# A change to a kernel

A Trainium2 kernel in raw Bass. Each change is traced through the code before it is run; then its result is given, and at the end why.

## The inputs

From the reference program:

~~~python
D_MODEL = 1024
BATCH = 1
SEQ = 512
DEPTH = 1
DEC_BATCH = 8
DEC_SEQ = 4
PAST_LEN = 2048
PAGE_SIZE = 128
ATT_HEADS = 8
ATT_KV_HEADS = 2
ATT_HEAD_DIM = 64
ATT_GROUP = ATT_HEADS // ATT_KV_HEADS
WINDOW = 128
ROPE_THETA = 10000.0
DN_HEADS = 4
DN_HEAD_DIM = 128
CONV_WIDTH = 4
DN_CHUNK = 64
MEM_LEN = 256
X_HEADS = 4
X_HEAD_DIM = D_MODEL // X_HEADS
N_KEYS = 128
N_EXPERTS = N_KEYS * N_KEYS
PEER_HEADS = 8
PEER_QDIM = 256
PEER_TOPK = 16
PEER_BLOCK = 128
LN_EPS = 1e-5
RMS_EPS = 1e-6
NEG_INF = -1e30
DEEPNORM_ALPHA = (2 * DEPTH) ** 0.25
DEEPNORM_BETA = (8 * DEPTH) ** -0.25
ATT_Q = ATT_HEADS * ATT_HEAD_DIM
ATT_KV = ATT_KV_HEADS * ATT_HEAD_DIM
DN_W = DN_HEADS * DN_HEAD_DIM
MIX_WIDTH = ATT_Q + DN_W
CONV_CH = 3 * DN_W
IN_SIZES = (ATT_Q, ATT_KV, ATT_KV, CONV_CH, DN_HEADS, DN_HEADS, DN_W)
IN_SPLITS = tuple(int(s) for s in np.cumsum(IN_SIZES)[:-1])
kernel_name = 'hymba_swa_gdn_peer_step'
~~~

The reference program's inputs, by name, type and shape:

~~~text
x_prompt: float32 [1, 512, 1024]
x_sample: float32 [8, 4, 1024]
cache_swa_k: float32 [1, 8, 128, 2, 64]
cache_swa_v: float32 [1, 8, 128, 2, 64]
state_dn: float32 [1, 8, 4, 128, 128]
state_dn_conv: float32 [1, 8, 3, 1536]
cache_mem_k: float32 [1, 8, 256, 4, 256]
cache_mem_v: float32 [1, 8, 256, 4, 256]
mem_prompt: float32 [1, 256, 1024]
w_in: float32 [1, 1024, 2824]
w_conv: float32 [1, 4, 1536]
dn_a_log: float32 [1, 4]
dn_dt_bias: float32 [1, 4]
dn_norm_g: float32 [1, 128]
attn_sinks: float32 [1, 8]
w_o: float32 [1, 1024, 1024]
ln1_g: float32 [1, 1024]
ln1_b: float32 [1, 1024]
w_cq: float32 [1, 1024, 1024]
w_ck: float32 [1, 1024, 1024]
w_cv: float32 [1, 1024, 1024]
w_co: float32 [1, 1024, 1024]
ln2_g: float32 [1, 1024]
ln2_b: float32 [1, 1024]
w_pq: float32 [1, 1024, 8, 256]
peer_keys1: float32 [1, 128, 128]
peer_keys2: float32 [1, 128, 128]
peer_u: float32 [1, 16384, 1024]
peer_v: float32 [1, 16384, 1024]
ln3_g: float32 [1, 1024]
ln3_b: float32 [1, 1024]
~~~

## The kernel

This version passes the check below. Parts that the changes do not touch are left out, as marked.

~~~python
from contextlib import ExitStack
import concourse.bass as bass
from concourse import mybir
F32 = mybir.dt.float32
F32R = mybir.dt.float32r
U32 = mybir.dt.uint32
ALU = mybir.AluOpType
ACT = mybir.ActivationFunctionType
AX = mybir.AxisListType.X
P = 128
D = 1024
KD = D // P
SEQ = 512
NB, NL = 8, 4
SAMP = NB * NL
TOK = SEQ + SAMP
HALF = TOK // 2
NT = 5
ROWS = [P, P, P, P, SAMP]
ALPHA = 2.0 ** 0.25
HD = 64
DNH, DK = 4, 128
MEM = 256
XH = 4
NK = 128
PH, TOPK = 8, 16
LN_EPS, RMS_EPS = 1e-5, 1e-6
NEG = -1e30
C_Q, C_K, C_V, C_CONV, C_B, C_Z = 0, 512, 640, 768, 2304, 2312
CONV = 1536
CCH = CONV // P
PADW = 3 + SEQ + NB * 7
LEVELS = 7
# ... lines 34 to 38 left out
K_ID = _cols(P)
K_SWA = _cols(2 * P)
K_SMP = _cols(P + SAMP)
K_UT = _cols(P)
K_ONE = _cols(P)
K_UTS = _cols(SAMP)
K_ONES = _cols(SAMP)
K_LEV = _cols(LEVELS * P)
K_BM = _cols(NB * SAMP)
K_BR = _cols(NB)
K_IOTA = _cols(NK)
K_COS = _cols(NT * 32)
K_SIN = _cols(NT * 32)
K_HEAD = _cols(P)
K_N = _at
ARENA = 53136
A_CST = 0
A_X = A_CST + K_N
A_XT = A_X + NT * D
A_FREE = A_XT + KD * TOK
# ... lines 59 to 90 left out
    def __init__(self, nc, dram):
        self.nc, self.dram = nc, dram
class Steps:
    def __init__(self, sem):
        self.sem, self.n = sem, 0
    def on(self, eng):
        self.eng = eng
        return self
    def __call__(self, ins):
        self.n += 1
        ins.then_inc(self.sem, 1)
        self.eng.wait_ge(self.sem, self.n)
def words(c, at, *shape, rows=P):
    n = 1
# ... lines 105 to 114 left out
def cst(c, at, n, rows=P):
    return c.tensors[0][0:rows, A_CST + at:A_CST + at + n]
def over(ap, axis, shape):
    return ap.unsqueeze(axis).broadcast_to(shape)
def bank(c, i, n=512, rows=P):
    return c.ps[0:rows, 512 * i:512 * i + n]
def tile_cols(n):
    return slice(P * n, P * n + ROWS[n])
A_HA = A_FREE
A_HD = A_HA + NT * 768
A_SIL = A_HD + NT * 520
A_NEWC = A_SIL + CCH * TOK
A_CS = A_NEWC + CCH * 27
A_CW = A_CS + CONV
A_RING = A_CW + CCH * 28
A_HC = A_RING + 4 * KD * 520
assert A_HC + CCH * PADW <= ARENA
PIECES = [(C_CONV, 512), (C_CONV + 512, 512), (C_CONV + 1024, 512), (C_B, 520), (C_Q, 512), (C_K, 256)]
# ... lines 133 to 168 left out
        def _(sp):
            sp.dma_start(cst(c, 0, K_N), d.consts).then_inc(consts_in, 16)
            for n in range(NT):
                src = d.x_prompt[0, P * n:P * n + P] if n < 4 else d.x_sample.rearrange("b l d -> (b l) d")
                sp.dma_start(xa[0:ROWS[n], n], src).then_inc(x_in[n], 16)
            sp.dma_start(cs[0:24], d.state_dn_conv[0].rearrange("b j c -> (b j) c")).then_inc(state_in, 16)
            sp.dma_start(cs[24:28], d.w_conv[0]).then_inc(state_in, 16)
            for p, (c0, w) in enumerate(PIECES):
                if p >= 4:
                    sp.wait_ge(group_done, last[p - 4] + 1)
                src = d.w_in[0].rearrange("(k p) c -> p k c", p=P)[:, :, c0:c0 + w]
                sp.dma_start(ring[:, p % 4, :, 0:w], src).then_inc(piece_in[p % 4], 16)
        @block.tensor
        def _(pe):
            pe.wait_ge(consts_in, 16)
            for g, item in enumerate(plan):
                if g >= 8:
                    pe.wait_ge(evacuated, g - 7)
                kind, p = item[0], item[1]
                if p is not None and first[p] == g:
                    pe.wait_ge(piece_in[p % 4], 16 * (p // 4 + 1))
                if p == 0 and first[p] == g:
                    pe.wait_ge(evacuated, 2 * NT)
                if kind == "x":
                    n, h = item[2:]
                    r = ROWS[n]
                    if h == 0:
                        pe.wait_ge(x_in[n], 16)
                    for j in range(4):
                        k = 4 * h + j
                        ins = pe.transpose(bank(c, g % 8)[:, r * j:r * j + r], xa[0:r, n, P * k:P * k + P], ident[0:r, 0:r])
                elif kind == "state":
                    pe.wait_ge(state_in, 32)
                    for j in range(CCH):
                        ins = pe.transpose(bank(c, g % 8)[:, 28 * j:28 * j + 28], cs[:, P * j:P * j + P], ident[0:28, 0:28])
                elif kind == "conv":
                    ch, h = item[2:]
                    j = ch % 4
                    for k in range(KD):
                        ins = pe.matmul(bank(c, g % 8, HALF), ring[:, p % 4, k, P * j:P * j + P],
                                        xt[:, k, HALF * h:HALF * h + HALF], start=(k == 0), stop=(k == KD - 1))
                else:
                    n, c0, w = item[2:5]
                    for k in range(KD):
                        ins = pe.matmul(bank(c, g % 8, w, ROWS[n]), xt[:, k, tile_cols(n)], ring[:, p % 4, k, c0:c0 + w],
                                        start=(k == 0), stop=(k == KD - 1))
                ins.then_inc(group_done, 1)
        @block.scalar
        def _(act):
            def silu(ch):
                act.wait_ge(conv_done, ch + 1)
                act.activation(sil[:, ch], sil[:, ch], ACT.Silu).then_inc(sil_done, 1)
            for g, item in enumerate(plan):
                act.wait_ge(group_done, g + 1)
                kind = item[0]
                src = bank(c, g % 8)
                if kind == "x":
                    n, h = item[2:]
                    r = ROWS[n]
                    ins = act.copy(xt[:, 4 * h:4 * h + 4, tile_cols(n)], src[:, 0:4 * r].rearrange("p (k t) -> p k t", k=4))
                elif kind == "state":
                    ins = act.copy(cw[:], src[:, 0:CCH * 28].rearrange("p (c j) -> p c j", j=28))
                elif kind == "conv":
                    ch, h = item[2:]
                    if h == 0:
                        ins = act.copy(hc[:, ch, 3:3 + HALF], src[:, 0:HALF])
                    else:
                        act.copy(hc[:, ch, 3 + HALF:3 + SEQ], src[:, 0:SEQ - HALF])
                        ins = act.copy(hcs[:, ch, :, 3:7], src[:, SEQ - HALF:HALF].rearrange("p (b l) -> p b l", l=NL))
                else:
                    n, c0, w, what = item[2:]
                    dst = {"b": hd[:, n, 0:8], "z": hd[:, n, 8:520], "q": ha[:, n, 0:512], "kv": ha[:, n, 512:768]}[what]
                    if what in "bz" and n == 4:
                        act.wait_ge(pads, 1)
                    ins = act.copy(dst[0:ROWS[n]], src[0:ROWS[n], 0:w])
                ins.then_inc(evacuated, 1)
                if kind == "conv" and item[3] == 1 and item[2] >= 1:
                    silu(item[2] - 1)
            silu(CCH - 1)
        @block.vector
        def _(v):
            step = c.dve_step.on(v)
            v.memset(hc[:, :, 0:3], 0.0)
            v.memset(hd[:, 4, :], 0.0).then_inc(pads, 1)
            v.wait_ge(evacuated, state_group + 1)
            v.wait_ge(pads, 1)
            for j in range(CCH):
                ins = v.tensor_copy(hcs[:, j, :, 0:3], cw[:, j, 0:24].rearrange("p (b j) -> p b j", j=3))
            step(ins)
            for ch in range(CCH):
                v.wait_ge(evacuated, conv_group[ch] + 1)
                yp = sil[:, ch, 0:SEQ]
                ys = sil[:, ch, SEQ:TOK].rearrange("p (b l) -> p b l", l=NL)
                for j in range(4):
                    w = cw[:, ch, 24 + j:25 + j]
                    if j == 0:
                        v.tensor_scalar(yp, hc[:, ch, 0:SEQ], w, None, ALU.mult)
                        ins = v.tensor_scalar(ys, hcs[:, ch, :, 0:NL], w, None, ALU.mult)
                    else:
                        v.scalar_tensor_tensor(yp, hc[:, ch, j:j + SEQ], w, yp, ALU.mult, ALU.add)
                        ins = v.scalar_tensor_tensor(ys, hcs[:, ch, :, j:j + NL], w, ys, ALU.mult, ALU.add)
                    if j < 3:
                        step(ins)
                ins.then_inc(conv_done, 1)
                v.tensor_copy(newc[:, ch, 0:3], hc[:, ch, SEQ:SEQ + 3])
                ins = v.tensor_copy(newc[:, ch, 3:27].rearrange("p (b j) -> p b j", j=3), hcs[:, ch, :, 4:7])
            step(ins)
A_CT = A_SIL + CCH * TOK + CCH * 27
A_MIX = A_CT + NT * CONV
A_SWA = A_MIX + NT * D
A_QR = A_SWA
A_QT = A_QR + NT * 640
A_SM = A_QT + 5 * TOK
A_PT = A_SM + 2 * 1024
A_KC = A_PT + 1024
A_VC = A_KC + NB * P
A_KCT = A_VC + NB * P
A_QM = A_KCT + NB * P
A_NCO = A_QM + NB * P
A_RT = A_SM
# ... lines 289 to 325 left out
        def _(sp):
            sp.dma_start(sink, d.attn_sinks[0].partition_broadcast(P)).then_inc(sink_in, 16)
            for j in range(4):
                sp.dma_start(sink_rows[SAMP * j:SAMP * j + SAMP], d.attn_sinks[0, j:8:4].partition_broadcast(SAMP),
                             allow_slow_non_contiguous=True).then_inc(sink_in, 16)
            sp.dma_start(kc[:], d.cache_swa_k[0].rearrange("b w h d -> w b (h d)")).then_inc(cache_in, 16)
            sp.dma_start(vc[:], d.cache_swa_v[0].rearrange("b w h d -> w b (h d)")).then_inc(cache_in, 16)
            sp.wait_ge(turned_out, 3)
            sp.dma_start(d.dn_conv_prompt[0, 0], nco[0:3]).then_inc(stored, 16)
            sp.dma_start(d.dn_conv_sample[0].rearrange("b j c -> (b j) c"), nco[3:27]).then_inc(stored, 16)
            sp.wait_ge(rotated, NT)
            flat = "b w h d -> b w (h d)"
            sp.dma_start(d.swa_k_prompt[0, 0].rearrange("w h d -> w (h d)"), qr[:, 3, 512:640]).then_inc(stored, 16)
            sp.dma_start(d.swa_v_prompt[0, 0].rearrange("w h d -> w (h d)"), ha[:, 3, 640:768]).then_inc(stored, 16)
            for b in range(NB):
                sp.dma_start(d.swa_k_sample[0].rearrange(flat)[b, P - NL:P], qr[NL * b:NL * b + NL, 4, 512:640]).then_inc(stored, 16)
                sp.dma_start(d.swa_v_sample[0].rearrange(flat)[b, P - NL:P], ha[NL * b:NL * b + NL, 4, 640:768]).then_inc(stored, 16)
            sp.wait_ge(cache_in, 32)
            sp.dma_start(d.swa_k_sample[0, :, 0:P - NL].rearrange("b w h d -> w b (h d)"), kc[NL:P]).then_inc(stored, 16)
            sp.dma_start(d.swa_v_sample[0, :, 0:P - NL].rearrange("b w h d -> w b (h d)"), vc[NL:P]).then_inc(stored, 16)
            sp.wait_ge(stored, 16 * (4 + 2 * NB + 2))
# ... lines 347 to 550 left out
UW = 4 * 4 * P + 4 * SAMP
A_QT2 = A_HA
A_S = A_QT2 + 2 * 3 * 512
A_NG = A_S + 512
A_S0 = A_SIL
A_AM = A_S0 + NB * 512
A_VN = A_AM + 1024
A_GB = A_VN + 512
A_QE = A_GB + 512
assert A_QE + 512 <= A_CT
A_T = A_MIX + NT * D
A_TT, A_AT, A_M1, A_QET, A_QK = (A_T + UW * i for i in range(1, 6))
A_X1 = A_T + 6 * UW
A_WM = A_X1 + 1024
# ... lines 565 to 587 left out
    def unit(base, n, rows=P):
        r = ROWS[n]
        return words(c, base + 512 * n, 4, r, rows=rows)
    def mask(k_prompt, k_sample, n):
        return cst(c, k_prompt, P) if n < 4 else cst(c, k_sample, SAMP, SAMP)
# ... lines 593 to 613 left out
        def _(sp):
            sp.dma_start(alog, d.dn_a_log[0].partition_broadcast(P)).then_inc(params_in, 16)
            sp.dma_start(dtb, d.dn_dt_bias[0].partition_broadcast(P)).then_inc(params_in, 16)
            sp.dma_start(ng, d.dn_norm_g[0].partition_broadcast(P)).then_inc(params_in, 16)
            sp.dma_start(s_s[:].rearrange("p b h v -> p (b h) v"), d.state_dn[0].rearrange("b h k v -> k (b h) v")).then_inc(states_in, 16)
            sp.wait_ge(s_new, 4)
            sp.dma_start(d.dn_state_prompt[0, 0].rearrange("h k v -> k h v"), s_p).then_inc(stored, 16)
            sp.wait_ge(s_new, 8)
            sp.dma_start(d.dn_state_sample[0].rearrange("b h k v -> k (b h) v"), s_s[:].rearrange("p b h v -> p (b h) v")).then_inc(stored, 16)
            sp.wait_ge(stored, 32)
# ... lines 624 to 916 left out
class LayerNorm:
# ... lines 918 to 921 left out
    SIZE = NT * 14
# ... lines 923 to 957 left out
L_G = A_FREE
R0 = L_G + 2 * D
R1, R2 = R0 + KD * D, R0 + 2 * KD * D
L_MEMT = R0 + 3 * KD * D
L_MEM = L_MEMT + KD * MEM
L_MKT = L_MEM + 2 * D
L_MV = L_MKT + KD * MEM
L_Q = L_MV + 2 * D
L_S = L_Q + KD * TOK
# ... lines 967 to 975 left out
def emptied(plan, g, engine):
    return sum(1 for item in plan[:g + 1] if item[-1] == engine)
# ... lines 978 to 994 left out
        def _(sp):
            sp.dma_start(mem, d.mem_prompt[0].rearrange("(m p) c -> p m c", p=P)).then_inc(mem_in, 16)
            sp.dma_start(w_o, d.w_o[0].rearrange(rows, p=P)).then_inc(wo_in, 16)
            ln.load(sp, d.ln1_g, d.ln1_b)
            sp.dma_start(w_ck, d.w_ck[0].rearrange(rows, p=P)).then_inc(wck_in, 16)
            sp.wait_ge(by_act, emptied(plan, last["mix"], "act"))
            sp.dma_start(w_cv, d.w_cv[0].rearrange(rows, p=P)).then_inc(wcv_in, 16)
            sp.wait_ge(done, last["mk"] + 1)
            sp.dma_start(w_ck, d.w_cq[0].rearrange(rows, p=P)).then_inc(c.wcq_in, 16)
            sp.wait_ge(done, last["mv"] + 1)
            sp.dma_start(w_cv, d.w_co[0].rearrange(rows, p=P)).then_inc(c.wco_in, 16)
            sp.wait_ge(by_act, emptied(plan, last["mv"], "act"))
            sp.dma_start(d.mem_k_prompt[0, 0].rearrange("(m p) h c -> p m (h c)", p=P), mk).then_inc(stored, 16)
            sp.dma_start(d.mem_v_prompt[0, 0].rearrange("(m p) h c -> p m (h c)", p=P), mv).then_inc(stored, 16)
            sp.wait_ge(stored, 32)
        @block.tensor
        def _(pe):
            for g, (kind, n, h, _) in enumerate(plan):
                if g >= 8:
                    who = plan[g - 8][-1]
                    pe.wait_ge(by_act if who == "act" else by_dve, emptied(plan, g - 8, who))
                o = bank(c, g % 8)
                if kind == "mix":
                    r = ROWS[n]
                    for j in range(4):
                        k = 4 * h + j
                        ins = pe.transpose(o[:, r * j:r * j + r], mix[0:r, n, P * k:P * k + P], ident[0:r, 0:r])
                elif kind == "mem":
                    pe.wait_ge(mem_in, 16)
                    for j in range(4):
                        k = 4 * h + j
                        ins = pe.transpose(o[:, P * j:P * j + P], mem[:, n, P * k:P * k + P], ident)
                elif kind == "out":
                    if (n, h) == (0, 0):
                        pe.wait_ge(wo_in, 16)
                        pe.wait_ge(by_act, emptied(plan, last["mix"], "act"))
                    for k in range(KD):
                        ins = pe.matmul(o[0:ROWS[n]], xt[:, k, tile_cols(n)], w_o[:, k, 512 * h:512 * h + 512], start=(k == 0), stop=(k == KD - 1))
                elif kind in ("mk", "mv"):
                    if (n, h) == (0, 0):
                        pe.wait_ge(wck_in if kind == "mk" else wcv_in, 16)
                        pe.wait_ge(by_act, emptied(plan, last["mem"], "act"))
                    w = w_ck if kind == "mk" else w_cv
                    for k in range(KD):
                        ins = pe.matmul(o, memt[:, k, P * n:P * n + P], w[:, k, 512 * h:512 * h + 512], start=(k == 0), stop=(k == KD - 1))
                elif kind == "mkt":
                    pe.wait_ge(by_act, emptied(plan, last["mk"], "act"))
                    for j in range(4):
                        k = 4 * h + j
                        ins = pe.transpose(o[:, P * j:P * j + P], mk[:, n, P * k:P * k + P], ident)
                else:
                    if h == 0:
                        pe.wait_ge(ln.normed, n + 1)
                    ins = turn_x(pe, c, n, h, g % 8)
                ins.then_inc(done, 1)
        @block.scalar
        def _(act):
            for g, (kind, n, h, who) in enumerate(plan):
                if who != "act":
                    if h:
                        ln.root(act, n)
                    continue
                act.wait_ge(done, g + 1)
                src = bank(c, g % 8)
                if kind == "mix":
                    r = ROWS[n]
                    cols = tile_cols(n)
                    ins = act.copy(xt[:, 4 * h:4 * h + 4, cols], src[:, 0:4 * r].rearrange("p (k t) -> p k t", k=4))
                elif kind in ("mem", "mkt"):
                    dst = memt if kind == "mem" else mkt
                    ins = act.copy(dst[:, 4 * h:4 * h + 4, P * n:P * n + P], src.rearrange("p (k t) -> p k t", k=4))
                elif kind in ("mk", "mv"):
                    ins = act.copy((mk if kind == "mk" else mv)[:, n, 512 * h:512 * h + 512], src)
                else:
                    ins = keep_turned_x(act, c, n, h, g % 8)
                ins.then_inc(by_act, 1)
        @block.vector
        def _(v):
            step = c.dve_step.on(v)
            for n in range(NT + 1):
                if n < NT:
                    r = ROWS[n]
                    for h in range(2):
                        g = plan.index(("out", n, h, "dve"))
                        v.wait_ge(done, g + 1)
                        x = xa[0:r, n, 512 * h:512 * h + 512]
                        ins = v.scalar_tensor_tensor(x, x, ALPHA, bank(c, g % 8, 512, r), ALU.mult, ALU.add)
                        ins.then_inc(by_dve, 1)
                    v.wait_ge(by_dve, 2 * n + 2)
                    ln.statistics(v, step, n)
                if n:
                    ln.finish(v, step, n - 1)
X_PT = R0
X_P = X_PT + XH * 2 * TOK
X_K, X_V = R1, R1 + 2 * 2 * D
X_KT = L_MEMT
X_QM = L_G
# ... lines 1092 to 1114 left out
        def _(sp):
            sp.wait_ge(q_done, 16)
            for b in range(NB):
                if b >= 2:
                    sp.wait_ge(k_used, b - 1)
                sp.dma_start(ks[:, b % 2].rearrange("p (m c) -> p m c", m=2), d.cache_mem_k[0, b].rearrange("(m p) h c -> p m (h c)", p=P)).then_inc(k_in[b % 2], 16)
                if b < 2:
                    sp.dma_start(vs[:, b].rearrange("p (m c) -> p m c", m=2), d.cache_mem_v[0, b].rearrange("(m p) h c -> p m (h c)", p=P)).then_inc(v_in[b], 16)
            sp.wait_ge(k_used, NB)
            ln.load(sp, d.ln2_g, d.ln2_b)
            for b in range(2, NB):
                sp.wait_ge(v_used, b - 1)
                sp.dma_start(vs[:, b % 2].rearrange("p (m c) -> p m c", m=2), d.cache_mem_v[0, b].rearrange("(m p) h c -> p m (h c)", p=P)).then_inc(v_in[b % 2], 16)
# ... lines 1128 to 1263 left out
        def _(v):
            step = c.dve_step.on(v)
            def maxima(n, b0):
                r = ROWS[n]
                if n < 4:
                    v.wait_ge(scored, n + 1)
                for i in range(2):
                    ins = v.tensor_reduce(mx[0:r, n, 2 * i:2 * i + 2], bank(c, b0 + i, 512, r).rearrange("p (h m) -> p h m", h=2), AX, ALU.max)
                step(ins)
                v.tensor_scalar(mx[0:r, n], mx[0:r, n], -scale, None, ALU.mult).then_inc(max_set, 1)
            def divide(n):
                r = ROWS[n]
                v.wait_ge(expd, n + 1)
                step(v.reciprocal(sums[0:r, n], sums[0:r, n]))
                x = pr[0:r, n % 2]
                v.tensor_tensor(x, x, over(sums[0:r, n], 2, [r, XH, MEM]), ALU.mult).then_inc(prob_set, 1)
            v.wait_ge(q_out, 16)
            bm = cst(c, K_BM, NB * SAMP).rearrange("p (b t) -> p b t", b=NB)
            v.tensor_tensor(qm[:], over(q[:, :, SEQ:TOK], 1, [P, NB, KD, SAMP]), over(bm, 2, [P, NB, KD, SAMP]), ALU.mult).then_inc(qm_set, 1)
            for n in range(5):
                if n < 4:
                    maxima(n, 2 * (n % 2))
                if n:
                    divide(n - 1)
            for b in range(NB):
                v.wait_ge(k_turned, b + 1)
                if b >= 2:
                    v.wait_ge(k_used, b - 1)
                dst = kt[:, b % 2].rearrange("p (c m t) -> p c m t", c=KD, m=2)
                for e in range(2):
                    ins = v.tensor_copy(dst[:, 4 * e:4 * e + 4, 1], bank(c, 2 + e).rearrange("p (c t) -> p c t", c=4))
                ins.then_inc(k_out_dve, 1)
            v.wait_ge(k_used, NB)
            maxima(4, 6)
            divide(4)
            for n in range(NT + 1):
                if n < NT:
                    r = ROWS[n]
                    for h in range(2):
                        v.wait_ge(od, 2 * n + h + 1)
                        x = xa[0:r, n, 512 * h:512 * h + 512]
                        v.scalar_tensor_tensor(x, x, ALPHA, bank(c, 4 + 2 * (n % 2) + h, 512, r), ALU.mult, ALU.add).then_inc(resid, 1)
                    v.wait_ge(resid, 2 * n + 2)
                    ln.statistics(v, step, n)
                if n:
                    ln.finish(v, step, n - 1)
HI, LO = 0, 1
def plain(ap):
    return ap.bitcast(F32)
def passes3(pe, out, weights, moving, start=True, stop=True):
    last = len(weights) - 1
    for k, (w, m) in enumerate(zip(weights, moving)):
        pe.matmul(out, w[HI], m[HI], start=start and k == 0, stop=False)
        pe.matmul(out, w[HI], m[LO], start=False, stop=False)
        ins = pe.matmul(out, w[LO], m[HI], start=False, stop=stop and k == last)
    return ins
F_SC = A_FREE
F_SC_END = F_SC + NT * 16 * NK
F_W = F_SC_END
F_Q = F_W + 4 * KD * 2 * NK
F_KEY = F_Q + 2 * 2 * TOK
F_END = F_KEY + 4 * NK
LOWEST = -3e38
def phase_scores(c):
    nc, d = c.nc, c.dram
    xt, xr = words(c, A_XT, KD, TOK), shaped(c.xr[:, :], 2, KD, TOK)
    w, wr = words(c, F_W, 4, KD, 2 * NK), shaped(c.wr[:, :], 2, 2, KD, 2 * NK)
    q, key, keyt = words(c, F_Q, 2, 2, TOK), words(c, F_KEY, 2, NK), words(c, F_KEY + 2 * NK, 2, NK)
    sc = words(c, F_SC, NT, 16, NK)
    ident = cst(c, K_ID, P)
    s = c.sem
    w_in, key_in = [s(f"w_pq_in{h}") for h in range(4)], s("peer_keys_in")
    keys_turned, keys_out = s("keys_turned"), s("keys_turned_out")
    x_hi, x_lo, w_hi, w_lo = s("x2_high_set"), s("x2_low_set"), s("w_pq_high_set"), s("w_pq_low_set")
    q_done, q_out, scored, score_out = s("peer_q_done"), s("peer_q_out"), s("peer_scored"), s("peer_scores_out")
    PAIRS = 3
    with nc.Block(no_gpsimd_drain=True) as block:
        @block.sync
        def _(sp):
            for h in range(PH):
                if h >= 4:
                    sp.wait_ge(w_lo, h - 3)
                sp.dma_start(w[:, h % 4], d.w_pq[0, :, h].rearrange("(k p) c -> p k c", p=P)).then_inc(w_in[h % 4], 16)
                if h == 0:
                    sp.dma_start(key[:, 0], d.peer_keys1[0]).then_inc(key_in, 16)
                    sp.dma_start(key[:, 1], d.peer_keys2[0]).then_inc(key_in, 16)
        @block.tensor
        def _(pe):
            pe.wait_ge(key_in, 32)
            for i in range(2):
                ins = pe.transpose(bank(c, 7)[:, NK * i:NK * i + NK], key[:, i], ident)
            ins.then_inc(keys_turned, 1)
            pe.wait_ge(x_lo, KD)
            def queries(h):
                pe.wait_ge(w_lo, h + 1)
                for i in range(4):
                    g = 4 * h + i
                    ch, half = i // 2, i % 2
                    if g >= 4:
                        pe.wait_ge(q_out, g - 3)
                    cols = slice(HALF * half, HALF * half + HALF)
                    ins = passes3(pe, bank(c, i, HALF), [[wr[:, h % 2, x, k, NK * ch:NK * ch + NK] for x in (HI, LO)] for k in range(KD)],
                                  [[xr[:, x, k, cols] for x in (HI, LO)] for k in range(KD)])
                    ins.then_inc(q_done, 1)
            def scores(h):
                pe.wait_ge(q_out, 4 * h + 4)
                if h == 0:
                    pe.wait_ge(keys_out, 1)
                for i in range(PAIRS):
                    if h:
                        pe.wait_ge(score_out, PAIRS * h - PAIRS + i + 1)
                    for n in range(2 * i, min(2 * i + 2, NT)):
                        for j in range(2):
                            o = bank(c, 4 + i, 512, ROWS[n])[:, 256 * (n % 2) + NK * j:256 * (n % 2) + NK * j + NK]
                            ins = pe.matmul(o, q[:, h % 2, j, tile_cols(n)], keyt[:, j], start=True, stop=True)
                    ins.then_inc(scored, 1)
            for h in range(PH + 1):
                if h < PH:
                    queries(h)
                if h:
                    scores(h - 1)
        @block.scalar
        def _(act):
            for k in range(KD):
                act.copy(xr[:, HI, k], xt[:, k]).then_inc(x_hi, 1)
            act.wait_ge(keys_turned, 1)
            act.copy(keyt[:], bank(c, 7, 2 * NK).rearrange("p (i k) -> p i k", i=2)).then_inc(keys_out, 1)
            def split(h):
                act.wait_ge(w_in[h % 4], 16 * (h // 4 + 1))
                if h >= 2:
                    act.wait_ge(q_done, 4 * h - 4)
                act.copy(wr[:, h % 2, HI], w[:, h % 4]).then_inc(w_hi, 1)
            split(0)
            for h in range(PH):
                if h + 1 < PH:
                    split(h + 1)
                for i in range(4):
                    act.wait_ge(q_done, 4 * h + i + 1)
                    if h >= 2 and i == 0:
                        act.wait_ge(scored, PAIRS * (h - 1))
                    act.copy(q[:, h % 2, i // 2, HALF * (i % 2):HALF * (i % 2) + HALF], bank(c, i, HALF)).then_inc(q_out, 1)
        @block.vector
        def _(v):
            for k in range(KD):
                v.wait_ge(x_hi, k + 1)
                v.tensor_tensor(xr[:, LO, k], xt[:, k], plain(xr[:, HI, k]), ALU.subtract).then_inc(x_lo, 1)
            def split(h):
                v.wait_ge(w_hi, h + 1)
                v.tensor_tensor(wr[:, h % 2, LO], w[:, h % 4], plain(wr[:, h % 2, HI]), ALU.subtract).then_inc(w_lo, 1)
            split(0)
            for h in range(PH):
                if h + 1 < PH:
                    split(h + 1)
                for i in range(PAIRS):
                    v.wait_ge(scored, PAIRS * h + i + 1)
                    if i < 2:
                        ins = v.tensor_copy(sc[:, 2 * i:2 * i + 2, 2 * h:2 * h + 2], bank(c, 4 + i).rearrange("p (n j k) -> p n j k", n=2, j=2))
                    else:
                        ins = v.tensor_copy(sc[0:SAMP, 4, 2 * h:2 * h + 2], bank(c, 6, 256, SAMP).rearrange("p (j k) -> p j k", j=2))
                    ins.then_inc(score_out, 1)
TG = 32
NTG = TOK // TG
UG = 2
NQ = NK // UG
QG = TG // 4
BEFORE = NQ - 2 * NTG
H_U = F_SC_END
H_UT = H_U + 2 * UG * D
H_G = H_UT + 2 * D
H_C = H_G + 2 * UG * TOK
H_E = H_C + PH * 256
H_V = H_E + PH * 256
H_B = H_V + 3 * 256
H_K = H_B + 6 * 128
H_T = H_K + NT * 3 * 128
H_END = H_T + 3 * TOK
F_HOT = F_SC
F_GST = (F_HOT + 4 * 2 * 4 * P, H_C)
assert F_GST[0] + NK * TG <= F_SC_END and NK * TG == 2 * PH * 256
def after(eng, sem, n):
    if not isinstance(n, int) or n > 0:
        eng.wait_ge(sem, n)
def looped(eng, first, stop, last, body):
    for i in range(first):
        body(i, i % 2)
    with eng.Fori(first, stop - 1, 2) as i:
        body(i, first % 2)
        body(i + 1, (first + 1) % 2)
    for i in range(stop, last):
        body(i, i % 2)
def loads(i, slot):
    return 16 * (i // 2 + 1) if isinstance(i, int) else (i - slot) * 8 + 16
def phase_hidden(c):
    nc, d = c.nc, c.dram
    xr = shaped(c.xr[:, :], 2, KD, TOK)
    sc = words(c, F_SC, NT, 16, NK)
    u, ut, hid = words(c, H_U, 2, UG, D), words(c, H_UT, 2, KD, P), words(c, H_G, 2, UG, TOK)
    utr = shaped(c.utr[:, :], 2, 2, KD, P)
    best, where, wheref = words(c, H_V, 16, 16), words(c, H_V + 256, 256).bitcast(U32), words(c, H_V + 512, 16, 16)
    where = where.rearrange("p (g k) -> p g k", g=16)
    cand, hot16 = words(c, H_C, PH, 256), words(c, H_E, PH, 256)
    row = [words(c, H_B + 128 * i, 128) for i in range(6)]
    top, pair, hi, lo, hif, lof = row[0], row[1].bitcast(U32), row[2].bitcast(U32), row[3].bitcast(U32), row[4], row[5]
    kept, kt = words(c, H_K, NT, 3, 128), words(c, H_T, 3, TOK)
    hot, gst = words(c, F_HOT, 4, 2, 4 * P), [words(c, a, NK, TG) for a in F_GST]
    ident, iota, one_head = cst(c, K_ID, P), cst(c, K_IOTA, NK), cst(c, K_HEAD, P)
    s = c.sem
    u_in, hid_stored, gates_stored = ([s(f"{x}{i}") for i in range(2)] for x in ("expert_u_in", "hidden_stored", "gates_stored"))
    turned, ut_kept, ut_low, hid_done, gelu_done = (s("expert_" + x) for x in ("u_turned", "u_kept", "u_low_set", "hidden_done", "gelu_done"))
    picked, pairs_turned, pairs_out, exps, sums, gates_set = (s("peer_" + x) for x in (
        "tile_picked", "pairs_turned", "pairs_turned_out", "gate_exps", "gate_sums", "gates_set"))
    hot_set, made, gkept = s("one_hots_set"), s("gates_made"), s("gates_kept")
    u_rows = d.peer_u[0].rearrange("(b a) d -> a b d", a=P)
    def engine_program(eng, group, between, tokens):
        looped(eng, 2, BEFORE, BEFORE, lambda q, slot: [group(q, slot, b) for b in range(UG)])
        between()
        def body(tg, slot):
            for j in range(2 * UG):
                group(BEFORE + tg * 2 + j // UG, j // UG, j % UG)
                tokens(tg, slot, j)
        looped(eng, 1, NTG - 2, NTG, body)
    with nc.Block(no_gpsimd_drain=True) as block:
        @block.sync
        def _(sp):
            def group(q, slot, b):
                if b == 0:
                    after(sp, turned, (q - 1) * (2 * UG))
                    sp.dma_start(u[:, slot], u_rows[:, bass.ds(q * UG, UG)]).then_inc(u_in[slot], 16)
                else:
                    if not isinstance(q, int) or q > 0:
                        store(q - 1, 1 - slot)
            def store(q, slot):
                sp.wait_ge(gelu_done, q * (2 * UG) + 2 * UG)
                sp.dma_start(c.hidden_dram[:, bass.ds(q * UG, UG)], hid[:, slot]).then_inc(hid_stored[slot], 16)
            def store_gates(tg, slot):
                sp.wait_ge(gkept, tg * QG + QG)
                sp.dma_start(c.gates_dram[:, bass.ds(tg, 1)].rearrange("p g k t -> p (g k) t"), gst[slot]).then_inc(gates_stored[slot], 16)
            def tokens(tg, slot, j):
                if j == 1 and (not isinstance(tg, int) or tg > 0):
                    store_gates(tg - 1, 1 - slot)
            engine_program(sp, group, lambda: None, tokens)
            store(NQ - 1, (NQ - 1) % 2)
            store_gates(NTG - 1, (NTG - 1) % 2)
            for i in range(2):
                sp.wait_ge(hid_stored[i], 16 * (NQ // 2))
                sp.wait_ge(gates_stored[i], 16 * ((NTG + 1 - i) // 2))
        @block.tensor
        def _(pe):
            def turn(n, slot, b):
                for h in range(2):
                    after(pe, ut_kept, 2 * n - 1 + h)
                    for j in range(4):
                        k = 4 * h + j
                        ins = pe.transpose(bank(c, h)[:, P * j:P * j + P], u[:, slot, b, P * k:P * k + P], ident)
                    ins.then_inc(turned, 1)
            def hidden(n, b):
                pe.wait_ge(ut_kept, 2 * n + 2)
                for h in range(2):
                    cols = slice(HALF * h, HALF * h + HALF)
                    after(pe, gelu_done, 2 * n - 1 + h)
                    for k in range(KD):
                        pe.matmul(bank(c, 2 + h, HALF), utr[:, b, HI, k], xr[:, HI, k, cols], start=(k == 0), stop=False)
                        pe.matmul(bank(c, 2 + h, HALF), utr[:, b, HI, k], xr[:, LO, k, cols], start=False, stop=False)
                pe.wait_ge(ut_low, 2 * n + 2)
                for h in range(2):
                    for k in range(KD):
                        ins = pe.matmul(bank(c, 2 + h, HALF), utr[:, b, LO, k], xr[:, HI, k, HALF * h:HALF * h + HALF], start=False, stop=(k == KD - 1))
                    ins.then_inc(hid_done, 1)
            def group(q, slot, b):
                n = q * UG + b
                if b == 0:
                    turn(n + 1, slot, 1)
                elif not isinstance(q, int) or q + 1 < NQ:
                    pe.wait_ge(u_in[1 - slot], loads(q + 1, 1 - slot))
                    turn(n + 1, 1 - slot, 0)
                hidden(n, b)
            def between():
                for n in range(NT):
                    r = ROWS[n]
                    pe.wait_ge(picked, n + 1)
                    if n >= 2:
                        pe.wait_ge(pairs_out, n - 1)
                    for i in range(3):
                        ins = pe.transpose(bank(c, 4 + n % 2)[:, r * i:r * i + r], kept[0:r, n, i], ident[0:r, 0:r])
                    ins.then_inc(pairs_turned, 1)
                pe.wait_ge(exps, 1)
                for h in range(2):
                    ins = pe.matmul(bank(c, 6 + h, HALF), one_head, kt[:, 2, HALF * h:HALF * h + HALF], start=True, stop=True)
                ins.then_inc(sums, 1)
            def tokens(tg, slot, j):
                if isinstance(tg, int) and tg == 0 and j == 0:
                    pe.wait_ge(gates_set, 1)
                for i in range(2 * j, 2 * j + 2):
                    g = tg * QG + i
                    pe.wait_ge(hot_set, g + 1)
                    after(pe, gkept, g - 3)
                    for t in range(4):
                        ins = pe.matmul(bank(c, 4 + i % 4)[:, P * t:P * t + P], hot[:, i % 4, 1, P * t:P * t + P], hot[:, i % 4, 0, P * t:P * t + P], start=True, stop=True)
                    ins.then_inc(made, 1)
            pe.wait_ge(u_in[0], 16)
            turn(0, 0, 0)
            engine_program(pe, group, between, tokens)
        @block.scalar
        def _(act):
            def keep(n, b):
                after(act, ut_low, 2 * n - 2)
                after(act, hid_done, 2 * n - 2)
                for h in range(2):
                    act.wait_ge(turned, 2 * n + 1 + h)
                    src = bank(c, h).rearrange("p (k a) -> p k a", k=4)
                    act.copy(utr[:, b, HI, 4 * h:4 * h + 4], src)
                    act.copy(ut[:, b, 4 * h:4 * h + 4], src).then_inc(ut_kept, 1)
            def group(q, slot, b):
                n = q * UG + b
                if b == 0 or not isinstance(q, int) or q + 1 < NQ:
                    keep(n + 1, 1 - b)
                if b == 0:
                    after(act, hid_stored[slot], loads(q, slot) - 16)
                for h in range(2):
                    act.wait_ge(hid_done, 2 * n + 1 + h)
                    act.activation(hid[:, slot, b, HALF * h:HALF * h + HALF], bank(c, 2 + h, HALF), ACT.Gelu_apprx_tanh).then_inc(gelu_done, 1)
            def between():
                for n in range(NT):
                    r = ROWS[n]
                    act.wait_ge(pairs_turned, n + 1)
                    act.copy(kt[:, :, tile_cols(n)], bank(c, 4 + n % 2, 3 * r).rearrange("p (i t) -> p i t", i=3)).then_inc(pairs_out, 1)
                act.wait_ge(pairs_out, NT)
                act.activation(kt[:, 2], kt[:, 2], ACT.Exp).then_inc(exps, 1)
            def tokens(tg, slot, j):
                if j == 0:
                    after(act, gates_stored[slot], loads(tg, slot) - 16)
                for i in range(2 * j, 2 * j + 2):
                    act.wait_ge(made, tg * QG + (i + 1))
                    act.copy(gst[slot][:, :, 4 * i:4 * i + 4].rearrange("p k t -> p t k"), bank(c, 4 + i % 4).rearrange("p (t k) -> p t k", t=4)).then_inc(gkept, 1)
            keep(0, 0)
            engine_program(act, group, between, tokens)
        @block.gpsimd
        def _(pool):
            def split(n, b):
                for h in range(2):
                    k = slice(4 * h, 4 * h + 4)
                    pool.wait_ge(ut_kept, 2 * n + 1 + h)
                    pool.tensor_tensor(utr[:, b, LO, k], ut[:, b, k], plain(utr[:, b, HI, k]), ALU.subtract).then_inc(ut_low, 1)
            def group(q, slot, b):
                if b == 0 or not isinstance(q, int) or q + 1 < NQ:
                    split(q * UG + (b + 1), 1 - b)
            split(0, 0)
            engine_program(pool, group, lambda: None, lambda tg, slot, j: None)
        @block.vector
        def _(v):
            step = c.dve_step.on(v)
            def best16(values, vals, idx, groups):
                for half in range(2):
                    k = slice(8 * half, 8 * half + 8)
                    for g in range(groups):
                        ins = v.max(vals(g)[:, k], values(g))
                    step(ins)
                    for g in range(groups):
                        ins = v.max_index(idx(g)[:, k], vals(g)[:, k], values(g))
                    step(ins)
                    if half == 0:
                        for g in range(groups):
                            ins = v.match_replace(values(g), vals(g)[:, k], values(g), LOWEST)
                        step(ins)
            for n in range(NT):
                r = ROWS[n]
                best16(lambda g: sc[0:r, n, g], lambda g: best[0:r, g], lambda g: where[0:r, g], 16)
                v.tensor_copy(wheref[0:r], where[0:r])
                b2 = best[0:r].rearrange("p (h s) k -> p s h k", s=2)
                c3 = cand[0:r].rearrange("p h (i j) -> p h i j", i=16)
                step(v.tensor_tensor(c3, over(b2[:, 0], 3, [r, PH, 16, 16]), over(b2[:, 1], 2, [r, PH, 16, 16]), ALU.add))
                t3, p3 = (x[0:r].rearrange("p (h k) -> p h k", h=PH) for x in (top, pair))
                best16(lambda g: cand[0:r, g], lambda g: t3[:, g], lambda g: p3[:, g], PH)
                v.tensor_scalar(hi[0:r], pair[0:r], 4, None, ALU.logical_shift_right)
                step(v.tensor_scalar(lo[0:r], pair[0:r], 15, None, ALU.bitwise_and))
                v.tensor_tensor(kept[0:r, n, 2].rearrange("p (h k) -> p h k", h=PH), t3, over(t3[:, :, 0], 2, [r, PH, 16]), ALU.subtract)
                v.tensor_copy(hif[0:r], hi[0:r])
                step(v.tensor_copy(lof[0:r], lo[0:r]))
                for i, x in enumerate((hif, lof)):
                    h3 = hot16[0:r].rearrange("p h (k j) -> p (h k) j", j=16)
                    h4 = hot16[0:r].rearrange("p h (k j) -> p h k j", j=16)
                    keys = wheref[0:r].rearrange("p (h s) k -> p s h k", s=2)[:, i]
                    step(v.tensor_tensor(h3, over(x[0:r], 2, [r, 128, 16]), over(iota[0:r, 0:16], 1, [r, 128, 16]), ALU.is_equal))
                    step(v.tensor_tensor(h4, h4, over(keys, 2, [r, PH, 16, 16]), ALU.mult))
                    ins = v.tensor_reduce(kept[0:r, n, i], h3, AX, ALU.add)
                    if i == 0:
                        step(ins)
                ins.then_inc(picked, 1)
                v.wait_ge(picked, n + 1)
            v.wait_ge(sums, 1)
            for h in range(2):
                cols = slice(HALF * h, HALF * h + HALF)
                step(v.reciprocal(cand[:, 0:2].rearrange("p a b -> p (a b)")[:, 0:HALF], bank(c, 6 + h, HALF)))
                ins = v.tensor_tensor(kt[:, 2, cols], kt[:, 2, cols], cand[:, 0:2].rearrange("p a b -> p (a b)")[:, 0:HALF], ALU.mult)
                if h == 0:
                    step(ins)
            ins.then_inc(gates_set, 1)
            v.wait_ge(gates_set, 1)
            def body(tg, slot):
                for j in range(QG):
                    after(v, made, tg * QG + (j - 3))
                    for t in range(4):
                        col = tg * TG + (4 * j + t)
                        v.tensor_scalar(hot[:, j % 4, 1, P * t:P * t + P], iota, kt[:, 1, bass.ds(col, 1)], None, ALU.is_equal)
                        ins = v.tensor_scalar(hot[:, j % 4, 0, P * t:P * t + P], iota, kt[:, 0, bass.ds(col, 1)], kt[:, 2, bass.ds(col, 1)],
                                              ALU.is_equal, ALU.mult)
                    ins.then_inc(hot_set, 1)
            looped(v, 1, NTG - 2, NTG, body)
GB = 4
NG = NK // GB
O_V = A_FREE
O_G = O_V + 2 * 2 * D
O_H = O_G + 2 * GB * TOK
O_GH = O_H + 2 * GB * TOK
O_END = O_GH + 2 * TOK
E_ACC = A_XT
def phase_combine(c):
    nc, d = c.nc, c.dram
    acc = words(c, E_ACC, KD, TOK)
    vv, gt, ht, gated = words(c, O_V, 2, 2, D), words(c, O_G, 2, NTG, GB, TG), words(c, O_H, 2, GB, TOK), words(c, O_GH, 2, TOK)
    vr, gr = shaped(c.vr[:, :], 2, 2, GB * D), shaped(c.gr[:, :], 2, 2, GB * TOK)
    s = c.sem
    v_in, g_in, h_in = ([s(f"{x}_in{i}") for i in range(2)] for x in ("expert_v", "gates", "hidden"))
    v_hi, v_lo, gated_set, g_hi, g_lo, out_done, added, cleared = (s("expert_" + x) for x in (
        "v_high_set", "v_low_set", "gated", "gated_high_set", "gated_low_set", "out_done", "added", "cleared"))
    v_rows = d.peer_v[0].rearrange("(b a) d -> a b d", a=P)
    OPS = 2 * KD
    PER = OPS // GB
    with nc.Block(no_gpsimd_drain=True) as block:
        @block.sync
        def _(sp):
            def body(g, slot):
                for e in range(2):
                    after(sp, v_lo, (g - 1) * GB + (2 * e + 2))
                    sp.dma_start(vv[:, e], v_rows[:, bass.ds(g * GB + 2 * e, 2)]).then_inc(v_in[e], 16)
                    if e == 0:
                        after(sp, gated_set, (g - 1) * GB)
                        sp.dma_start(gt[:, slot].rearrange("p g b t -> p g (b t)"),
                                     c.gates_dram[:, :, bass.ds(g * GB, GB)].rearrange("p g b t -> p g (b t)")).then_inc(g_in[slot], 16)
                        sp.dma_start(ht[:, slot], c.hidden_dram[:, bass.ds(g * GB, GB)]).then_inc(h_in[slot], 16)
            looped(sp, 2, NG, NG, body)
        @block.tensor
        def _(pe):
            def body(g, slot):
                pe.wait_ge(v_lo, g * GB + GB)
                pe.wait_ge(g_lo, g * GB + GB)
                for i in range(OPS):
                    ch, h = i // 2, i % 2
                    after(pe, added, g * OPS + (i - 7))
                    passes3(pe, bank(c, i % 8, HALF), [[vr[:, slot, x, D * b + P * ch:D * b + P * ch + P] for x in (HI, LO)] for b in range(GB)],
                            [[gr[:, slot, x, TOK * b + HALF * h:TOK * b + HALF * h + HALF] for x in (HI, LO)] for b in range(GB)]).then_inc(out_done, 1)
            looped(pe, 2, NG, NG, body)
        @block.scalar
        def _(act):
            def body(g, slot):
                after(act, out_done, (g - 1) * OPS)
                for b in range(GB):
                    n = g * GB + b
                    if b % 2 == 0:
                        act.wait_ge(v_in[b // 2], g * 16 + 16)
                    act.copy(vr[:, slot, HI, D * b:D * b + D], vv[:, b // 2, b % 2]).then_inc(v_hi, 1)
                    act.wait_ge(gated_set, n + 1)
                    act.copy(gr[:, slot, HI, TOK * b:TOK * b + TOK], gated[:, b % 2]).then_inc(g_hi, 1)
            looped(act, 2, NG, NG, body)
        @block.gpsimd
        def _(pool):
            def body(g, slot):
                for b in range(GB):
                    pool.wait_ge(v_hi, g * GB + (b + 1))
                    pool.tensor_tensor(vr[:, slot, LO, D * b:D * b + D], vv[:, b // 2, b % 2], plain(vr[:, slot, HI, D * b:D * b + D]),
                                       ALU.subtract).then_inc(v_lo, 1)
            looped(pool, 2, NG, NG, body)
        @block.vector
        def _(v):
            def add(g, part):
                for i in range(PER * part, PER * part + PER):
                    ch, h = i // 2, i % 2
                    v.wait_ge(out_done, g * OPS + (i + 1))
                    after(v, added, g * OPS + (i - 15))
                    a = acc[:, ch, HALF * h:HALF * h + HALF]
                    v.tensor_tensor(a, a, bank(c, i % 8, HALF), ALU.add).then_inc(added, 1)
            def gate(g, slot, b):
                n = g * GB + b
                after(v, g_lo, n - 1)
                v.tensor_tensor(gated[:, b % 2].rearrange("p (g t) -> p g t", t=TG), ht[:, slot, b].rearrange("p (g t) -> p g t", t=TG),
                                gt[:, slot, :, b], ALU.mult).then_inc(gated_set, 1)
            def body(g, slot):
                v.wait_ge(g_in[slot], loads(g, slot))
                v.wait_ge(h_in[slot], loads(g, slot))
                for b in range(GB):
                    n = g * GB + b
                    gate(g, slot, b)
                    if b == 0:
                        after(v, out_done, (g - 1) * OPS)
                    v.wait_ge(g_hi, n + 1)
                    v.tensor_tensor(gr[:, slot, LO, TOK * b:TOK * b + TOK], gated[:, b % 2], plain(gr[:, slot, HI, TOK * b:TOK * b + TOK]),
                                    ALU.subtract).then_inc(g_lo, 1)
                    if not isinstance(g, int) or g > 0:
                        add(g - 1, b)
            v.memset(acc[:], 0.0).then_inc(cleared, 1)
            v.wait_ge(cleared, 1)
            looped(v, 2, NG, NG, body)
            for part in range(GB):
                add(NG - 1, part)
def phase_finish(c):
    nc, d = c.nc, c.dram
    xa, acc, ident = words(c, A_X, NT, D), words(c, E_ACC, KD, TOK), cst(c, K_ID, P)
    ln = LayerNorm(c, "ln3", words(c, A_FREE, 2 * D), A_FREE + 2 * D)
    turned, resid, stored = c.sem("ffn_turned"), c.sem("ffn_residual_set"), c.sem("y_stored")
    with nc.Block(no_gpsimd_drain=True) as block:
        @block.sync
        def _(sp):
            ln.load(sp, d.ln3_g, d.ln3_b)
            for n in range(NT):
                sp.wait_ge(ln.normed, n + 1)
                dst = d.y_prompt[0, P * n:P * n + P] if n < 4 else d.y_sample.rearrange("b l d -> (b l) d")
                sp.dma_start(dst, xa[0:ROWS[n], n]).then_inc(stored, 16)
            sp.wait_ge(stored, 16 * NT)
        @block.tensor
        def _(pe):
            for n in range(NT):
                r = ROWS[n]
                for h in range(2):
                    g = 2 * n + h
                    if g >= 8:
                        pe.wait_ge(resid, g - 7)
                    for j in range(4):
                        ins = pe.transpose(bank(c, g % 8, 512, r)[:, P * j:P * j + P], acc[:, 4 * h + j, tile_cols(n)], ident)
                    ins.then_inc(turned, 1)
        @block.scalar
        def _(act):
            for n in range(NT):
                ln.root(act, n)
        @block.vector
        def _(v):
            step = c.dve_step.on(v)
            for n in range(NT + 1):
                if n < NT:
                    r = ROWS[n]
                    for h in range(2):
                        g = 2 * n + h
                        v.wait_ge(turned, g + 1)
                        x = xa[0:r, n, 512 * h:512 * h + 512]
                        v.scalar_tensor_tensor(x, x, ALPHA, bank(c, g % 8, 512, r), ALU.mult, ALU.add).then_inc(resid, 1)
                    v.wait_ge(resid, 2 * n + 2)
                    ln.statistics(v, step, n)
                if n:
                    ln.finish(v, step, n - 1)
_INS = ["x_prompt", "x_sample", "cache_swa_k", "cache_swa_v", "state_dn", "state_dn_conv", "cache_mem_k", "cache_mem_v",
        "mem_prompt", "w_in", "w_conv", "dn_a_log", "dn_dt_bias", "dn_norm_g", "attn_sinks", "w_o", "ln1_g", "ln1_b",
        "w_cq", "w_ck", "w_cv", "w_co", "ln2_g", "ln2_b", "w_pq", "peer_keys1", "peer_keys2", "peer_u", "peer_v",
        "ln3_g", "ln3_b"]
_OUTS = [("y_prompt", (1, SEQ, D)), ("y_sample", (NB, NL, D)), ("swa_k_prompt", (1, 1, P, 2, HD)),
         ("swa_v_prompt", (1, 1, P, 2, HD)), ("dn_state_prompt", (1, 1, DNH, DK, DK)), ("dn_conv_prompt", (1, 1, 3, CONV)),
         ("mem_k_prompt", (1, 1, MEM, XH, D // XH)), ("mem_v_prompt", (1, 1, MEM, XH, D // XH)),
         ("swa_k_sample", (1, NB, P, 2, HD)), ("swa_v_sample", (1, NB, P, 2, HD)),
         ("dn_state_sample", (1, NB, DNH, DK, DK)), ("dn_conv_sample", (1, NB, 3, CONV))]
def run_phases(c, phases):
    nc = c.nc
    for phase in phases:
        own = []
        c.sem = lambda name: own.append(nc.alloc_semaphore(name)) or own[-1]
        phase(c)
        nc.clear_and_free_semaphores(own)
        nc.all_engine_barrier()
def hymba_step(nc, dram):
    with ExitStack() as ctx:
        c = Program(nc, dram)
        c.shared_sem = lambda name: ctx.enter_context(nc.semaphore(name))
        c.ps = ctx.enter_context(nc.psum_tensor("ps", [P, 8 * 512], F32))
        c.dve_step = Steps(c.shared_sem("dve_step"))
        c.act_step = Steps(c.shared_sem("act_step"))
        c.gates_dram = nc.dram_tensor("gates", (P, NTG, NK, TG), F32)[:, :, :, :]
        c.hidden_dram = nc.dram_tensor("hidden", (P, NK, TOK), F32)[:, :, :]
        c.tensors = {0: ctx.enter_context(nc.sbuf_tensor("kept", [P, A_FREE], F32))}
        def memory(scope, name, start, end):
            c.tensors[start] = scope.enter_context(nc.sbuf_tensor(name, [P, end - start], F32))
            scope.callback(c.tensors.pop, start)
        def high_low(scope, name, n):
            return scope.enter_context(nc.sbuf_tensor(name, [P, n], F32R))
        with ExitStack() as layer:
            memory(layer, "layer", A_FREE, ARENA)
            run_phases(c, (phase_project, phase_window, phase_delta, phase_mix, phase_cross))
        with ExitStack() as search:
            c.xr = high_low(search, "x2_high_low", 2 * KD * TOK)
            memory(search, "scores", F_SC, F_SC_END)
            with ExitStack() as queries:
                c.wr = high_low(queries, "w_pq_high_low", 4 * KD * 2 * NK)
                memory(queries, "queries", F_SC_END, F_END)
                run_phases(c, (phase_scores,))
            with ExitStack() as experts:
                c.utr = high_low(experts, "u_high_low", 4 * D)
                memory(experts, "experts", F_SC_END, H_END)
                run_phases(c, (phase_hidden,))
        with ExitStack() as outputs:
            c.vr = high_low(outputs, "v_high_low", 4 * GB * D)
            c.gr = high_low(outputs, "gated_high_low", 4 * GB * TOK)
            memory(outputs, "outputs", A_FREE, O_END)
            run_phases(c, (phase_combine,))
        with ExitStack() as finish:
            memory(finish, "last_norm", A_FREE, A_FREE + 3 * D)
            run_phases(c, (phase_finish,))
def kernel(**inputs):
    from collections import namedtuple
    import numpy as np
    import concourse.bacc as bacc
    from concourse.bass_utils import run_bass_kernel_spmd
    nc = bacc.Bacc("TRN2", target_bir_lowering=False, num_devices=1)
# ... lines 1872 to 1875 left out
    for name, a in arrays.items():
        aps[name] = nc.dram_tensor(name, a.shape, mybir.dt.from_np(a.dtype), kind="ExternalInput").ap()
    for name, shape in _OUTS:
        aps[name] = nc.dram_tensor(name, shape, F32, kind="ExternalOutput").ap()
# ... lines 1880 to 1883 left out
~~~

## The check

Each version is built for the chip and then run in the instruction-level simulator with its race detector on. The run must end, and the outputs must be finite and agree with the reference within bounds. A version can fail by a data race, a semaphore race, a deadlock, NaN or inf, wrong values, a read of memory that it has not written, or a refusal by the build. The simulator fills memory that was never written with NaN and refuses most reads of bytes that still belong to an earlier tile.

## Change 1, to the kernel above

~~~diff
--- before.py
+++ after.py
@@ -1481,7 +1481,7 @@
             for j in range(2 * UG):
                 group(BEFORE + tg * 2 + j // UG, j // UG, j % UG)
                 tokens(tg, slot, j)
-        looped(eng, 1, NTG - 2, NTG, body)
+        looped(eng, 3, NTG, NTG, body)
     with nc.Block(no_gpsimd_drain=True) as block:
         @block.sync
         def _(sp):
@@ -1668,7 +1668,7 @@
                         ins = v.tensor_scalar(hot[:, j % 4, 0, P * t:P * t + P], iota, kt[:, 0, bass.ds(col, 1)], kt[:, 2, bass.ds(col, 1)],
                                               ALU.is_equal, ALU.mult)
                     ins.then_inc(hot_set, 1)
-            looped(v, 1, NTG - 2, NTG, body)
+            looped(v, 3, NTG, NTG, body)
 GB = 4
 NG = NK // GB
 O_V = A_FREE
~~~

### Trace

1. The diff has two hunks.
- Hunk 1, inside `engine_program`: the token loop goes from `looped(eng, 1, NTG - 2, NTG, body)` to `looped(eng, 3, NTG, NTG, body)`. SP, PE, ACT and Pool use it. It touches, among others, indices tg and q, buffers u, ut, utr, hid, gst, hot, banks 0 to 7, and semaphores u_in, turned, ut_kept, ut_low, hid_done, gelu_done, hid_stored, gates_stored, made, gkept.
- Hunk 2, on the Vector engine: the same change of bounds for the one-hot loop. It touches hot, kt, hot_set and made.

2. Constants: TOK = 512 + 32 = 544, `NTG = TOK // TG` = 17, `NQ = NK // UG` = 64, `BEFORE = NQ - 2 * NTG` = 30. The old loop ran tg 0 as a Python int, `Fori(1, 14, 2)` over 1, 3, ..., 13 (tg 1 to 14), then 15 and 16 as ints. The new one runs 0, 1, 2 as ints, then `Fori(3, 16, 2)` over 3, 5, ..., 15 (tg 3 to 16), then `range(17, 17)`, which is empty. Every tg from 0 to 16 runs once, so no trip is lost.

3. Do the slots keep their parity? Inside the loop `body(i, first % 2)` gives slot 1 for tg 3, and `body(i + 1, ...)` gives slot 0 for tg 4. The old loop also gave odd tg slot 1. For ACT, `loads(tg, slot) - 16` at tg 3 is (3 - 1) * 8 + 16 - 16 = 16, the int form gives 16 * 2 - 16 = 16. At tg 16, slot 0, it is 128, and gates_stored[0] has 8 stores from tg 0, 2, ..., 14, which is 128. This closes.

4. Vector loop, hunk 2: at tg 16, t and j at their last, `col = tg * TG + (4 * j + t)` = 512 + 31 = 543, inside kt's 544 columns. The body has no int guard, only `after(v, made, tg * QG + (j - 3))`, at the last 128 + 4 = 132 of 136. The conversion to a register index changes nothing here.

5. SP: `group` at b 0 loads q, at tg 16 q is 62 and 63, so `bass.ds(q * UG, UG)` ends at row 128 of 128. Its guard `q > 0` and the token guard `tg > 0` concern only the start, which is still int. `store(NQ - 1, ...)` and `store_gates(NTG - 1, ...)` come after the loop. SP loads no q of 64.

6. Are there guards that concern the end? PE has `elif not isinstance(q, int) or q + 1 < NQ:`. ACT and Pool have `if b == 0 or not isinstance(q, int) or q + 1 < NQ:`. They skip the prefetch of a next block only when q is a Python int. Before the change q = 30 + 32 + 1 = 63 came from tg = 16 as an int, so 64 < 64 was false and the prefetch was skipped. Now tg is `i + 1` with i the loop register, so q is an expression, `not isinstance(q, int)` is true, and the prefetch is issued for q = 63 as well.

7. A middle trip, tg 8: q = 46 and 47. At q 47, b 1, slot 1, PE waits u_in[0] for `loads(48, 0)` = 48 * 8 + 16 = 400. Even loads 0, 2, ..., 48 number 25, which is 400. SP reaches q 48 in its next body, needing turned >= 47 * 4 = 188, met by the turns of n up to 93. The steady state closes.

8. Last trip, tg 16, j 3: q = 63, slot 1, b 1. PE executes `pe.wait_ge(u_in[1 - slot], loads(q + 1, 1 - slot))`, that is u_in[0] >= (64 - 0) * 8 + 16 = 528. u_in[0] is incremented only by SP's load of even q: 0, 2, ..., 62, 32 loads, 512 in all. No other line increments it. The wait for 528 is never met.

9. Who hangs with PE? `hidden(127, 1)` comes after that wait in PE's program, so hid_done stays at 254. ACT runs `keep(128, 0)`: it waits for ut_low and hid_done at 254, which are met, then `act.wait_ge(turned, 257)`. Turned reaches 2 * 128 = 256 from n 0 to 127, so ACT also stops. Pool waits in `split(128, 0)` for ut_kept >= 257 of 256. SP's final `store(63, 1)` waits gelu_done >= 256, but the last GELUs of n 127 never run.

10. Could a fault come sooner? The loop's trips up to q 62 use the same waits as the former dynamic trips, with the values of steps 3 and 7. The int trips 1 and 2 use `after` with ints and `loads` in its int form: `loads(34, 0)` gives 288 both ways. The wrong turn of n 128 would have read a stale u slot, but it sits behind the unmet wait. No operand shape or engine changes, and the largest run-time indices stay inside (steps 4 and 5), so there is no ground for a refusal by the build.

11. Ranking: the only fault found is the unmet PE wait at q 63, 528 against a total of 512, certain on every schedule, with ACT and Pool stuck on 257 against 256. Everything before it is ordered as before. The forecast is that the run stops in `phase_hidden` with engines waiting for ever.

Verdict before the run: it deadlocks (chance of passing: 2 in 100).

### Result

The version deadlocked.

~~~text
DeadlockException: Deadlock detected!
simulate(): machine quiescent with 8 timeline(s) still parked — deadlock:
  The program has branches, so an instruction said to be still to come may never run.
  Core 0: PE is stuck at I-13866 (FusedRegOps, just before kernel.py:1517): expert_u_in0 (Sem102) is 512 and must be >= 528. Everything found on this core that adds to it has run; SP I-6383 (DMACopy, kernel.py:1491) is the last in program order.
  Core 0: ACT is stuck at I-9368 (TensorCopy, kernel.py:1574): expert_u_turned (Sem108) is 256 and must be >= 257. PE I-7944 (Matmult, kernel.py:1517) adds 1 on each pass of its loop, and PE is stuck in that loop at I-13866; 15 more instructions would add to it.
  Core 0: DVE is stuck at I-11983 (EventSemaphore): barrier_Pool_Activation_PE_DVE_SP_release (Sem97) is 0 and must be >= 1. PL I-11987 (EventSemaphore, just before kernel.py:1827) would add 4, but comes 7 instructions after I-9638, where PL is stuck; 5 more instructions would add to it.
  Core 0: PL is stuck at I-9638 (TensorTensor, kernel.py:1606): expert_u_kept (Sem109) is 256 and must be >= 257. ACT I-9101 (TensorCopy, kernel.py:1575) adds 1 on each pass of its loop, and ACT is stuck in that loop at I-9368; 15 more instructions would add to it.
  Core 0: SP is stuck at I-6427 (DMACopy, kernel.py:1497): expert_gelu_done (Sem112) is 254 and must be >= 256. ACT I-9115 (Activation, kernel.
~~~

## Trying a fix

Steps 6, 8 and 9 found it: `expert_u_in0` 512 against 528 stops PE, then `expert_u_turned` and `expert_u_kept` 256 against 257 stop ACT and Pool. The stop bound in `engine_program` must leave q 63 an int; Vector's loop has no end guard. The message is cut.

~~~diff
--- before.py
+++ after.py
@@ -1482,5 +1482,5 @@
                 group(BEFORE + tg * 2 + j // UG, j // UG, j % UG)
                 tokens(tg, slot, j)
-        looped(eng, 3, NTG, NTG, body)
+        looped(eng, 3, NTG - 2, NTG, body)
     with nc.Block(no_gpsimd_drain=True) as block:
         @block.sync
~~~

The four engines now run tg 0 to 2 as ints, 3 to 14 in the register loop, and 15 and 16 as ints. At q 63 the three guards compare 64 with 64 and skip the prefetch, so no wait exceeds its total. Slots keep parity, and Vector's new bounds stay, with counts that still match at `made` and `hot_set`. The remaining risk is a fault that the deadlock hid, likely small, since every trip keeps its old waits. Chance of passing: 95 in 100.

The patched version passed the check.

The pass confirms that the shorter register loop in `engine_program` cures the fault; the patched version was not run on a chip. It adds no wait. It gives up the part of the change that took tg 15 and 16 into the loop for SP, PE, ACT and Pool, while the first bound 3 and Vector's full loop stay. SP has no end guard, so a stop bound passed per engine is another place to mend.

## Why change 1 failed

A test on `isinstance(q, int)` is decided when the program is built, so it can skip the last prefetch only for a q that is a Python int. Before the change, the bound `NTG - 2` kept tg 15 and 16 out of the register loop and protected these lines.

A chip would hang too (not run): the wait exceeds all increments, which is the unsatisfiable wait that the Trainium skill's "Debugging Trainium Hangs" lists.

The trace in hindsight. The forecast before the run was right. Step 6 decided it, by finding that the end guards work only on Python ints, and step 8 put it in numbers. Step 9's counts hold when recounted. The failing run supports step 4's closing of the Vector loop, since DVE is reported at the barrier, beyond its one-hot work, and the patched version passes with that loop's new bounds. It also keeps 3 as the first bound, which bears out step 10 on the int trips 1 and 2. No step rested on left-out lines.

To carry over. When a change moves trips between Python-unrolled and register loops, list every `isinstance(..., int)` guard at both ends. For each trip that becomes a register trip, recount the wait it now issues against the total of increments.
